# A change to a kernel

A Trainium2 kernel in Tile. Each change is traced through the code before it is run; then its result is given, and at the end why.

## The inputs

From the reference program:

~~~python
D_MODEL = 1024
BATCH = 1
SEQ = 1024
DEPTH = 1
MEM_LEN = 256
N_MIXERS = 4
GROUP_WIDTH = D_MODEL // N_MIXERS
DIL_HEADS = 4
DIL_HEAD_DIM = GROUP_WIDTH // DIL_HEADS
DIL_BRANCHES = ((128, 1), (512, 4), (2048, 16))
ATTN_BLOCK = 128
RET_HEADS = 4
RET_DK = GROUP_WIDTH // RET_HEADS
RET_DV = GROUP_WIDTH // RET_HEADS
RET_CHUNK = 128
GLA_HEADS = 4
GLA_DV = GROUP_WIDTH // GLA_HEADS
GLA_DK = GLA_DV // 2
GLA_GATE_RANK = 16
GLA_TAU = 16.0
GLA_CHUNK = 64
S5_CH = 16
S5_GROUPS = GROUP_WIDTH // S5_CH
S5_STATE = 64
S5_DT_MIN = 1e-3
S5_DT_MAX = 1e-1
MEM_HEADS = 4
MEM_HEAD_DIM = D_MODEL // MEM_HEADS
D_FF = (8 * D_MODEL + 767) // 768 * 256
DEEPNORM_ALPHA = (2 * DEPTH) ** 0.25
DEEPNORM_BETA = (8 * DEPTH) ** -0.25
LN_EPS = 1e-5
NEG_INF = -1e30
D_IN = sum(IN_SIZES)
kernel_name = 'hybrid_dilated_ret_gla_s5_block'
_first_inputs = setup_inputs
_narrow_inputs = setup_inputs
~~~

The reference program's inputs, by name, type and shape:

~~~text
x: float32 [1, 1024, 1024]
mem: float32 [1, 256, 1024]
w_in: float32 [1, 1024, 2832]
ret_gn_g: float32 [1, 256]
gla_w_gate: float32 [1, 16, 128]
gla_b_gate: float32 [1, 128]
gla_gn_g: float32 [1, 256]
s5_a_re: float32 [1, 16, 64]
s5_a_im: float32 [1, 16, 64]
s5_log_dt: float32 [1, 16]
s5_b_re: float32 [1, 16, 64, 16]
s5_b_im: float32 [1, 16, 64, 16]
s5_c_re: float32 [1, 16, 16, 64]
s5_c_im: float32 [1, 16, 16, 64]
s5_d: float32 [1, 16, 16]
s5_w_glu: float32 [1, 256, 256]
s5_b_glu: float32 [1, 256]
w_mix_out: float32 [1, 1024, 1024]
ln_mix_g: float32 [1, 1024]
ln_mix_b: float32 [1, 1024]
w_mem_q: float32 [1, 1024, 1024]
w_mem_kv: float32 [1, 1024, 2048]
w_mem_o: float32 [1, 1024, 1024]
ln_mem_g: float32 [1, 1024]
ln_mem_b: float32 [1, 1024]
w_ff_gate: float32 [1, 1024, 2816]
w_ff_up: float32 [1, 1024, 2816]
w_ff_down: float32 [1, 2816, 1024]
ln_ff_g: float32 [1, 1024]
ln_ff_b: float32 [1, 1024]
~~~

## The kernel

This version passes the check below. Parts that the changes do not touch are left out, as marked.

~~~python
import math
from contextlib import ExitStack
import numpy as np
import concourse.bass as bass
import concourse.tile as tile
from concourse import mybir
F32 = mybir.dt.float32
F32R = mybir.dt.float32r
I32 = mybir.dt.int32
U8 = mybir.dt.uint8
BF16 = mybir.dt.bfloat16
AF = mybir.ActivationFunctionType
ALU = mybir.AluOpType
PSUM = bass.MemoryType.PSUM
P = 128
S = 1024
NT = S // P
D = 1024
KC = D // P
DFF = 2816
NFF = DFF // P
ALPHA = 2.0 ** 0.25
EPS = 1e-5
WCH = 1024
C4 = 37
NPAIR = NFF // 2
NFIRST = 3
HV = ("A11", "A12", "A22", "S1", "S2", "S3", "S4")
SUW = 1024 + 3 * P
class Kernel:
    def __init__(self, ctx, tc, a):
        self.tc, self.nc, self.a, self.es = tc, tc.nc, a, ctx
        self.c4 = ctx.enter_context(tc.tile_pool(name="c4", bufs=C4))
        self.cst = ctx.enter_context(tc.tile_pool(name="cst", bufs=1))
        self.sp = ctx.enter_context(tc.tile_pool(name="sp", bufs=4))
        self.wp = ctx.enter_context(tc.tile_pool(name="wp", bufs=1))
        self.psx = ctx.enter_context(ExitStack())
        self.ps = self.psx.enter_context(tc.tile_pool(name="ps", bufs=2, space=PSUM))
        dr = ctx.enter_context(tc.tile_pool(name="ydr", bufs=1, space=bass.MemoryType.DRAM))
        self.ydr = [dr.tile([P, 1024], F32, tag=f"ydr{k}", name=f"ydr{k}") for k in range(9)]
        self.sur = [dr.tile([P, SUW], F32, tag=f"sur{k}", name=f"sur{k}") for k in range(2)]
        dt = lambda n, w: dr.tile([P, w], F32, tag=n, name=n)
# ... lines 43 to 55 left out
    def pin(self, i):
        if self.pinned and self.pe is not None:
            self.order(i, self.pe)
        self.pe = i
        return i
    def mm(self, *a, **k):
        return self.pin(self.nc.tensor.matmul(*a, **k))
    def tp(self, out, in_):
        return self.pin(self.nc.tensor.transpose(out, in_, self.ident))
    def bank(self, s, n=512):
        return self.ps.tile([P, n], F32, tag="ps", name=self.nm(s))
    def tr(self, s):
        return self.ps.tile([P, 4, P], F32, tag="tr", name=self.nm(s))
    def two(self, s):
        return self.ps.tile([P, 1024], F32, tag="pd", name=self.nm(s))
    def next_w(self, ahead=3):
        while self.wq and len(self.wi) <= ahead:
            self.wi.append(self.loadw(*self.wq.pop(0)))
        return self.wi.pop(0)
    def item(self, name, gen, srcs):
        self.items.append((name, gen, srcs))
        self.wq += [q if isinstance(q, tuple) else (q,) for q in srcs]
    def fill(self, limit):
        while True:
            if self.fg is None:
                if self.fi > limit:
                    return None
                self.fg = self.items[self.fi][1]
            try:
                return next(self.fg)
            except StopIteration:
                self.fg = None
                self.fi += 1
    def weave(self, mixer, limit, rate=1.0):
        at = {it[0]: i for i, it in enumerate(self.items)}
# ... lines 91 to 104 left out
    def nm(self, s):
        self.n += 1
        return f"{s}{self.n}"
    def const(self, name, shape, dt=F32, pool=None):
        t = (pool or self.cst).tile(shape, dt, tag=name, name=self.nm(name))
        self.nc.sync.dma_start(t, self.a[name])
        return t
    def big(self, s, dt=F32):
        t = self.c4.tile([P, 1024], dt, tag="c4", name=self.nm(s))
        i = self.nc.gpsimd.memset(t[:, 0:2].bitcast(F32), 0.0)
        if self.touch is not None:
            self.order(i, self.touch)
        self.touch = i
        return t
    def half(self, s, dt=F32):
        return self.sp.tile([P, 512], dt, tag="t2", name=self.nm(s))
    def small(self, s, shape, dt=F32, bufs=4):
        return self.sp.tile(shape, dt, tag=s, name=self.nm(s), bufs=bufs)
    def split(self, hi, lo, src):
        return (self.nc.scalar.copy(out=hi, in_=src),
                self.nc.vector.tensor_tensor(out=lo, in0=src, in1=hi.bitcast(F32), op=ALU.subtract))
    def split_all(self, parts):
        for hi, lo, src in parts:
            self.nc.scalar.copy(out=hi, in_=src)
        for hi, lo, src in parts:
            self.last = self.nc.vector.tensor_tensor(out=lo, in0=src, in1=hi.bitcast(F32), op=ALU.subtract)
    def loadw(self, src, n=1024):
        raw = self.wp.tile([P, WCH], F32, tag="wraw", name=self.nm("wraw"), bufs=3)
        load = self.nc.sync.dma_start(raw[:, :n], src)
        hi = self.wp.tile([P, WCH], F32R, tag="whi", name=self.nm("whi"), bufs=4)
        lo = self.wp.tile([P, WCH], F32R, tag="wlo", name=self.nm("wlo"), bufs=4)
        self.last_load = (load, *self.split(hi[:, :n], lo[:, :n], raw[:, :n]))
        return hi[:, :n], lo[:, :n]
    def gate(self, ins, anchor):
        self.tc.add_manual_dep(ins.ins, anchor.ins.name, mybir.DependencyInfo(
            mybir.DependencyClass.Sync, mybir.DependencyReason.DATA), reason="late")
        return ins
    def order(self, ins, before):
        self.tc.add_manual_dep(ins.ins, before.ins.name, mybir.DependencyInfo(
            mybir.DependencyClass.NoSync, mybir.DependencyReason.DATA), reason="order")
        return ins
    def mm3(self, out, l, r, start, stop, **k):
        mm = self.mm
        mm(out, l[0], r[0], start=start, stop=False, **k)
        mm(out, l[0], r[1], start=False, stop=False, **k)
        mm(out, l[1], r[0], start=False, stop=stop, **k)
    def copy(self, out, in_):
        self.alt ^= 1
        if self.alt:
            return self.nc.scalar.copy(out=out, in_=in_)
        return self.nc.vector.tensor_copy(out, in_)
# ... lines 156 to 183 left out
    def bcast_row(self, name):
        t = self.big(name)
        self.gate(self.nc.sync.dma_start(t, self.a[name]), self.last)
        return t
    def residual(self, x, sl, i, ps, scale):
        if i == 0:
            self.acc[id(x)] = self.small("lnacc", [P, 8], bufs=9)
        a = self.acc[id(x)]
        return self.nc.vector.scalar_tensor_tensor(out=x[:, sl], in0=x[:, sl], scalar=scale, in1=ps, op0=ALU.mult,
                                                   op1=ALU.add, accum_out=a[:, i:i + 1])
    def layer_norm(self, x, g, b, n):
        nc = self.nc
        m = self.small("lnm", [P, 1])
        nc.vector.tensor_reduce(out=m, in_=self.acc.pop(id(x))[:, :n], axis=mybir.AxisListType.X, op=ALU.add)
        nc.vector.tensor_scalar(out=m, in0=m, scalar1=-1.0 / D, scalar2=None, op0=ALU.mult)
        sq = self.half("sq").bitcast(BF16)
        v = self.small("lnv", [P, 1])
        nc.scalar.activation(out=sq, in_=x, func=AF.Square, bias=m, scale=1.0, accum_out=v)
        nc.vector.tensor_scalar(out=v, in0=v, scalar1=1.0 / D, scalar2=EPS, op0=ALU.mult, op1=ALU.add)
        rs = self.rsqrt(v, 1, "ln")
        nc.vector.scalar_tensor_tensor(out=x, in0=x, scalar=m, in1=g, op0=ALU.add, op1=ALU.mult)
        nc.vector.scalar_tensor_tensor(out=x, in0=x, scalar=rs, in1=b, op0=ALU.mult, op1=ALU.add)
# ... lines 206 to 232 left out
    def transpose_x(self, x, dst, tt):
        c0 = (tt % 4) * P
        for q in range(2):
            ps = self.tr("xt")
            for k in range(4):
                kk = 4 * q + k
                self.tp(ps[:, k, :], x[:, kk * P:(kk + 1) * P])
            self.split_all([[d[2 * q + kp].rearrange("p (k t) -> p k t", k=2)[:, :, c0:c0 + P] for d in dst]
                            + [ps[:, 2 * kp:2 * kp + 2, :]] for kp in range(2)])
    def new_xT(self, s, ks=range(4)):
        return [{k: self.big(s, F32R) for k in ks} for _ in range(2)]
    @staticmethod
    def kT(xT, k):
        return [x[k // 2][:, (k % 2) * 512:(k % 2) * 512 + 512] for x in xT]
    def mem_load(self):
        m = [[], []]
        for i in range(2):
            raw = self.wp.tile([P, WCH], F32, tag="wraw", name=self.nm("wraw"), bufs=3)
            self.gate(self.nc.sync.dma_start(raw[:, :1024], self.a["memT"][i]), self.last)
            hi, lo = self.big("memh", F32R), self.big("meml", F32R)
            self.split(hi, lo, raw[:, :1024])
            m[0].append(hi)
            m[1].append(lo)
        self.memT = m
# ... lines 257 to 281 left out
    def load_y(self, k):
        raw = self.big("yraw")
        self.gate(self.nc.sync.dma_start(raw, self.ydr[k]), self.late)
        return raw
    def mix_pre(self, hf, anchor):
        raw = [self.big("yraw") for _ in range(2)]
        for k in range(4, 8):
            self.gate(self.nc.sync.dma_start(raw[k // 2 - 2][:, (k % 2) * 512:(k % 2) * 512 + 512],
                                             self.ydr[k][:, hf * 512:(hf + 1) * 512]), anchor)
        self.yT.append(self.new_xT("yT", (2, 3)))
        for k in range(2):
            self.split(self.yT[hf][0][2 + k], self.yT[hf][1][2 + k], raw[k])
    def y_lhs(self, k, tt):
        return [x[:, (tt % 4) * P:(tt % 4 + 1) * P] for x in self.kT(self.yT[tt // 4], k)]
    def mix_part(self, tt, c, w, ks, scale, acc):
        ps = self.bank("mx")
        for k in ks:
# ... lines 299 to 309 left out
    def fill_mixcd(self):
        self.X = []
        for tt in range(NT):
            self.X.append(self.big("X"))
            self.gate(self.nc.sync.dma_start(self.X[tt], self.a["x"][tt]), self.last)
        for c in range(2):
            w = [self.next_w() for _ in range(2)]
            for tt in range(NT):
                yield from self.mix_part(tt, c, w, range(4, 8), ALPHA, False)
# ... lines 319 to 342 left out
    def fill_q(self, hf, h):
        xT = self.x1T[hf]
        q = self.t[f"q{hf}{h}"] = [self.big("q", F32R) for _ in range(2)]
        ps = self.two("q")
        for f in range(2):
            w = self.next_w()
            for k in range(KC):
                self.mm3(ps[:, f * 512:(f + 1) * 512], [x[:, k * P:(k + 1) * P] for x in w], self.kT(xT, k),
                         k == 0, k == KC - 1)
                if f == 1 and k == KC - 1:
                    self.split_all([[x[:, c:c + 512] for x in (*q, ps)] for c in (0, 512)])
                yield 0.65
# ... lines 355 to 357 left out
        ps = [pp[t // 2][:, t % 2, :] for t in range(4)]
# ... lines 359 to 375 left out
    def mem_turn(self, pm):
        pT = [self.big("pT", F32R) for _ in range(2)]
        ps = [self.tr("pt") for _ in range(2)]
        for mt in range(2):
            for t in range(4):
                self.tp(ps[mt][:, t, :], pm[:, t, mt * P:(mt + 1) * P])
        for mt in range(2):
            sl = slice(mt * 512, (mt + 1) * 512)
            self.split(pT[0][:, sl], pT[1][:, sl], ps[mt].rearrange("p a b -> p (a b)"))
        return pT
    def mem_pv(self, pT, h):
        o = [self.big("oT", F32R) for _ in range(2)]
        ps = self.two("pv")
        ps = [ps[:, :512], ps[:, 512:]]
        for dt in range(2):
            for mt in range(2):
                c = h * 256 + dt * P
                self.mm3(ps[dt], [self.V[i][mt][:, c:c + P] for i in range(2)],
                         [x[:, mt * 512:(mt + 1) * 512] for x in pT], mt == 0, mt == 1)
        self.split_all([[x[:, dt * 512:(dt + 1) * 512] for x in o] + [ps[dt]] for dt in range(2)])
        return o
    def mem_heads(self, hf):
# ... lines 398 to 401 left out
        yield f"q{hf}1"
        def scores(h):
            pm[h] = self.mem_scores(self.t.pop(f"q{hf}{h}"), h)
        scores(0)
        yield 6.0
        pT = self.mem_turn(pm.pop(0))
# ... lines 408 to 412 left out
        pT = self.mem_turn(pm.pop(1))
# ... lines 414 to 417 left out
        pT = self.mem_turn(pm.pop(2))
# ... lines 419 to 424 left out
        w, ps = [self.next_w() for _ in range(4)], self.two("wo")
# ... lines 426 to 429 left out
        pT = self.mem_turn(pm.pop(3))
# ... lines 431 to 436 left out
    def xt_new(self, hf):
        if hf:
            self.x1T[1] = self.new_xT("xT")
        else:
            self.xr, self.xv = {}, {}
    def xt(self, t):
        if self.xr is None:
            self.transpose_x(self.X[t], self.x1T[t // 4], t)
        else:
            self.x2_turn(t)
    def x2_turn(self, t):
        th, c0 = t // 4, (t % 4) * P
# ... lines 449 to 460 left out
    def x2_version(self, name, src):
        v = self.xv[name] = [[self.big("xv", F32R) for _ in range(2)] for _ in range(2)]
        for kp in range(2):
            self.split(v[0][kp], v[1][kp], src[kp])
# ... lines 465 to 479 left out
    def o_part(self, ps, oT, w, t, ks):
        for k in ks:
            lhs = [oT[i][k // 2][:, (k % 2) * 512 + t * P:(k % 2) * 512 + t * P + P] for i in range(2)]
            r = [x[:, (k % 2) * 512:(k % 2) * 512 + 512] for x in w[k // 2]]
            self.mm3(ps[:, t * 512:(t + 1) * 512], lhs, r, k == 0, k == KC - 1)
# ... lines 485 to 525 left out
        for hf in range(2):
# ... lines 527 to 535 left out
    def down_sums(self, i):
        nc = self.nc
        raw = [self.big("dw") for _ in range(2)]
        for r, f in zip(raw, (i, i + NPAIR)):
            nc.sync.dma_start(r, self.a["w_down"][f])
        (b11, b12), (b21, b22) = [(q[:, :512], q[:, 512:]) for q in raw]
        for n, o, x, y in (("T1", b11, b12, b11), ("T3", b12, b22, b12), ("T2", b22, b22, b11), ("T4", b21, b21, b22)):
            nc.gpsimd.tensor_tensor(out=o, in0=x, in1=y, op=ALU.subtract)
            nc.sync.dma_start(self.tdr[i][n], o)
    def versions(self, *raws):
        hi = self.wp.tile([P, WCH], F32R, tag="whi", name=self.nm("whi"), bufs=4)
        lo = self.wp.tile([P, WCH], F32R, tag="wlo", name=self.nm("wlo"), bufs=4)
        for c, raw in zip((0, 512), raws) if len(raws) > 1 else ((0, raws[0]),):
            n = raw.shape[-1]
            self.split(hi[:, c:c + n], lo[:, c:c + n], raw)
        return hi, lo
    def gu_stream(self):
        nc, g = self.nc, self.nc.gpsimd
        wt = lambda: self.wp.tile([P, WCH], F32, tag="wraw", name=self.nm("wraw"), bufs=3)
        def load(t, i, q):
            nc.sync.dma_start(t, self.a["w_gu"][i, q])
            return t
        def sub(o, x, y, op=ALU.subtract):
            g.tensor_tensor(out=o, in0=x, in1=y, op=op)
# ... lines 560 to 582 left out
    def more_v(self, n):
        while len(self.vi) < n:
            v = next(self.vs, None)
            if v is None:
                break
            self.vi.append(v)
    def next_v(self, ahead=2):
        self.more_v(ahead + 1)
        return self.vi.pop(0)
    def gu_prod(self, ps, name, start):
        w, x = self.next_v(), self.xv[name]
        for m in range(2):
            for k in range(4):
                c = m * 512 + k * P
                self.mm3(ps[m], [q[:, c:c + P] for q in w], [q[k // 2][:, (k % 2) * 512:(k % 2) * 512 + 512] for q in x],
                         start and k == 0, k == 3, skip_group_check=True)
            yield m
# ... lines 600 to 612 left out
    def gu_rest(self, i, e1, h):
# ... lines 614 to 616 left out
        H = lambda t, m: t[:, m * 512:m * 512 + 512]
        tt = lambda e, o, x, y, op=ALU.add: e.tensor_tensor(out=o, in0=x, in1=y, op=op)
        def finish(t, m, src):
            tt(v, H(t, m), src[m], H(t, m))
            if m == 0:
                nc.scalar.activation(out=H(t, 0), in_=H(t, 0), func=AF.Silu)
            else:
                tt(v, H(t, 0), H(t, 0), H(t, 1), ALU.mult)
# ... lines 625 to 634 left out
        st = lambda n, t: nc.sync.dma_start(d[n], t)
# ... lines 636 to 649 left out
    def down_raw(self, i, an, bn):
        nc, r = self.nc, self.wp.tile([P, WCH], F32, tag="wraw", name=self.nm("wraw"), bufs=3)
        nc.sync.dma_start(r[:, :512], self.hdr[i][an])
        b = self.tdr[i][bn] if bn[0] == "T" else self.a["w_down"][i + (bn[1] == "2") * NPAIR][
            :, (bn[2] == "2") * 512:(bn[2] == "2") * 512 + 512]
        nc.sync.dma_start(r[:, 512:], b)
        return r
    def down_stream(self, names):
        for an, bn in names:
            for i in range(NPAIR):
                yield self.versions(self.down_raw(i, an, bn))
    def ffn(self, out):
# ... lines 662 to 664 left out
        self.ps = self.psx.enter_context(self.tc.tile_pool(name="pf", bufs=8, space=PSUM, reuse_waits="tile"))
        self.bank = lambda s: self.ps.tile([P, 512], F32, tag="b", name=self.nm(s))
# ... lines 667 to 670 left out
        def mid():
            self.xt(7)
            self.g0 = [self.big(n) for n in ("gr", "gr", "gs", "gs")]
            self.x2_sums()
# ... lines 675 to 684 left out
        def more_x(ts):
            for t in ts:
                self.X.append(self.big("X"))
                nc.sync.dma_start(self.X[t], self.xdr[t])
# ... lines 689 to 693 left out
        def keep(i):
            raw = self.down_raw(i, "A22", "T4")
            kept.append([self.big("dv", F32R) for _ in range(2)])
            self.split(*kept[-1], raw)
        def add(x, sl, ps, scale):
            nc.vector.scalar_tensor_tensor(out=x[:, sl], in0=x[:, sl], scalar=scale, in1=ps, op0=ALU.mult, op1=ALU.add)
        def product(ps, start, evict, ahead=()):
            for i in range(NPAIR):
                w = self.next_v()
                if i in ahead:
                    keep(len(kept))
                for j in range(4):
                    self.mm3(ps[j], [q[:, j * P:(j + 1) * P] for q in w], [q[:, 512:] for q in w],
                             start and i == 0, i == NPAIR - 1, skip_group_check=True)
                    if i == NPAIR - 1:
                        evict(j, ps[j])
        def low(j, ps):
            self.residual(X[j], hs[1], 1, ps, 1.0)
            self.last_norm(j, g, b, out, hs)
        def high(j, ps):
            self.residual(X[4 + j], hs[1], 0, ps, 1.0)
            add(X[4 + j], hs[0], ps, ALPHA)
        r, ac = [[self.bank(n) for _ in range(4)] for n in ("dr", "da")]
        product(r, True, lambda j, ps: add(X[j], hs[0], ps, ALPHA))
        product(ac, True, lambda j, ps: self.residual(X[j], hs[0], 0, ps, 1.0))
        more_x(range(4, 8))
        product(ac, False, lambda j, ps: add(X[j], hs[1], ps, ALPHA), (1, 4, 7, 10))
        r = [self.bank("dr") for _ in range(4)]
        product(r, True, lambda j, ps: add(X[4 + j], hs[1], ps, ALPHA), (1, 4, 7, 10))
        product(r, False, low, (2, 5, 8))
        product(ac, False, high)
        for j in range(4):
            ps = self.bank("dn")
# ... lines 727 to 730 left out
    def load_xk(self, k, eng):
# ... lines 732 to 734 left out
        for hf in range(2):
            sl = slice(hf * 512, (hf + 1) * 512)
            i = (eng.dma_start(raw[:, sl], self.a["xT"][k][:, sl]), nc.scalar.copy(out=self.xh[k][:, sl], in_=raw[:, sl]),
                 nc.vector.tensor_tensor(
                     out=self.xl[k][:, sl], in0=raw[:, sl], in1=self.xh[k][:, sl].bitcast(F32), op=ALU.subtract))
# ... lines 740 to 744 left out
    def chain(self, ins):
        if self.prev is not None:
            for i, e in zip(ins, self.prev):
                self.order(i, e)
        self.prev = ins
    def xm(self, k, sl):
        return [self.xh[k][:, sl], self.xl[k][:, sl]]
    def proj_first(self):
        self.xh, self.xl = [None] * KC, [None] * KC
        self.prev, self.w0 = None, []
        self.pinned = True
        acc = [self.two("p0"), self.two("p0"), [self.bank("p0"), self.bank("p0")]]
        acc = [[a[:, :512], a[:, 512:]] for a in acc[:2]] + acc[2:]
        warm = self.tr("warm").rearrange("p a b -> p (a b)")
        for _ in range(4):
            self.mm(warm[:, :256], self.zero[:, :P], self.zero[:, :256], start=True, stop=True)
        w0 = self.a["w_p0"]
        self.wq += [(w0[0][:, :384], 384), (w0[0][:, 384:], 384)] + [(w0[kp], 768) for kp in range(1, 4)]
# ... lines 763 to 774 left out
                for f in range(3):
                    for hf in range(2):
                        c = (k % 2 * 384 if k >= 2 else 0) + f * P
                        self.mm3(acc[f][hf], [x[:, c:c + P] for x in w],
                                 self.xm(k, slice(hf * 512, (hf + 1) * 512)), k == 0, k == KC - 1)
            self.s5_setup()
        self.su = []
        for f in range(2):
            t = self.big("su")
            for hf in range(2):
                o = t.rearrange("p (s c) -> p s c", c=P)[:, :, hf * 64:(hf + 1) * 64]
                self.nc.scalar.copy(out=o, in_=acc[f][hf].rearrange("p (c s) -> p s c", s=8))
            self.su.append(t)
            self.nc.sync.dma_start(self.sur[f][:, 3 * P:], t)
        t = self.big("gq")
        for hf in range(2):
            self.last = self.nc.scalar.copy(out=t[:, hf * 512:(hf + 1) * 512], in_=acc[2][hf])
        self.nc.sync.dma_start(self.ydr[8], t)
    def ev_q(self, name):
        t = [None, None]
        self.t[name] = t
        def evac(hf, ps):
            if hf == 0:
                t[:] = [self.big("q", F32R) for _ in range(2)]
            sl, r = slice(hf * 512, (hf + 1) * 512), [slice(0, 64), slice(64, 128)]
            self.split_all([[t[h][r[h], sl], t[h][r[1 - h], sl], ps[r[h]]] for h in range(2)])
        return evac
    def ev_k(self, name):
        res = [None, None, None]
        self.t[name] = res
        def evac(hf, ps):
            if hf == 0:
                for h in range(3):
                    res[h] = self.big("k", F32R)
            sl = slice(hf * 512, (hf + 1) * 512)
            r = [slice(0, 64), slice(64, 128)]
            for h in range(2):
                self.nc.scalar.copy(out=res[h][r[1 - h], sl], in_=ps[r[h]])
            self.split_all([[res[h][r[h], sl], res[2][r[h], sl], ps[r[h]]] for h in range(2)])
        return evac
    def ev_fm(self, name, i):
        def evac(hf, ps):
            if hf == 0:
                self.t.setdefault(name, {})[i] = self.big(name)
            self.last = self.copy(self.t[name][i][:, hf * 512:(hf + 1) * 512], ps)
        return evac
    def fill_fm(self, evacs, pre=None):
        if pre:
            pre()
        for evac in evacs:
            w = self.next_w()
            for hf in range(2):
                ps = self.bank("fm")
                for k in range(KC):
                    self.mm3(ps, [x[:, k * P:(k + 1) * P] for x in w], self.xm(k, slice(hf * 512, (hf + 1) * 512)),
                             k == 0, k == KC - 1)
                    if k == KC - 1:
                        evac(hf, ps)
                    yield 0.65
    def fill_v(self, name, n):
        c = 4 if n == 256 else 3
        w = [self.next_w() for _ in range(-(-KC // c))]
        out = []
        for tt in range(NT):
            if tt % 4 == 0:
                out.append(self.pre.pop(0) if self.pre else self.big(name))
            ps = self.bank(name, n)
            for k in range(KC):
                self.mm3(ps, self.xm(k, slice(tt * P, (tt + 1) * P)),
                         [x[:, (k % c) * n:(k % c + 1) * n] for x in w[k // c]], k == 0, k == KC - 1)
                if k == KC - 1:
                    o = out[tt // 4][:, (tt % 4) * 256:(tt % 4 + 1) * 256]
                    if n > 256:
                        self.last = self.nc.scalar.copy(out=o, in_=ps[:, :256])
                        self.nc.scalar.copy(out=self.glow[:, tt, :], in_=ps[:, 256:])
                    else:
                        self.last = self.centred(o, ps)
                    self.t[name] = [out[q // 4][:, (q % 4) * 256:(q % 4 + 1) * 256] for q in range(tt + 1)]
                yield 0.34
    def centred(self, out, src):
        nc = self.nc
        m = self.small("vm", [P, 4])
        g = lambda q: q.rearrange("p (h e) -> p h e", h=4)
        nc.vector.tensor_reduce(out=m, in_=g(src), axis=mybir.AxisListType.X, op=ALU.add)
        nc.vector.tensor_scalar(out=m, in0=m, scalar1=-1.0 / 64, scalar2=None, op0=ALU.mult)
        return nc.vector.tensor_tensor(out=g(out), in0=g(src), in1=m.unsqueeze(2).to_broadcast([P, 4, 64]), op=ALU.add)
    def dilated(self, f):
        nc = self.nc
        yield from ("dv", f"q{f}", f"k{f}")
        q, k, v = self.t[f"q{f}"], self.t[f"k{f}"], self.t["dv"]
        Z = []
        for h in range(2):
            z = self.big("Z")
            nc.sync.dma_start(z, self.a["dil_bias"][2 * f + h])
            Z.append(z)
        pb, tb = [self.big("dp") for _ in range(2)], [self.big("dpT") for _ in range(3)]
        y = self.big("ya")
        st, l, o, rl = {}, {}, {}, {}
        def scores(j):
            i, h = j // 2, j % 2
            n = (i + 1) * P
            if h == 0:
                l[i] = self.small("dl", [P, 2])
            s = st[j] = self.two("ds")
            for c0 in range(0, n, 512):
                c1 = min(n, c0 + 512)
                r, qt = slice(64 * h, 64 * h + 64), slice(i * P, (i + 1) * P)
                self.mm(s[:, c0:c1], q[h][:, qt], k[h][:, c0:c1], start=True, stop=False)
                self.mm(s[:, c0:c1], q[h][r, qt], k[2][r, c0:c1], start=False, stop=True)
            p = pb[j % 2]
            m = self.small("dm", [P, 1])
            nc.vector.tensor_tensor_reduce(out=p[:, :n], in0=s[:, :n], in1=Z[h][:, 1024 - n:],
                                           scale=0.125, scalar=-3e38, op0=ALU.add, op1=ALU.max, accum_out=m)
            nc.vector.tensor_scalar(out=m, in0=m, scalar1=-1.0, scalar2=None, op0=ALU.mult)
            nc.scalar.activation(out=p[:, :n], in_=p[:, :n], func=AF.Exp, bias=m, scale=1.0,
                                 accum_out=l[i][:, h:h + 1])
        def turn(j):
            i = j // 2
            p, pT, t = pb[j % 2], tb[j % 3], st.pop(j)
            for b in range(i + 1):
                self.tp(t[:, b * P:(b + 1) * P], p[:, b * P:(b + 1) * P])
            n = (i + 1) * P
            for c0 in range(0, n, 512):
                c1 = min(n, c0 + 512)
                self.copy(pT[:, c0:c1], t[:, c0:c1])
        def values(i):
            if i % 4 == 0:
                o[i // 4], rl[i // 4] = self.tr("do"), self.half("drl")
            for b in range(i + 1):
                for h in range(2):
                    hh = 2 * f + h
                    self.mm(o[i // 4][64 * h:64 * h + 64, i % 4, :], v[b][:, hh * 64:(hh + 1) * 64],
                            tb[(2 * i + h) % 3][:, b * P:(b + 1) * P], start=b == 0, stop=b == i, tile_position=(0, 64 * h))
            nc.vector.reciprocal(out=l[i], in_=l[i])
            nc.vector.tensor_copy(rl[i // 4][:, (i % 4) * P:(i % 4 + 1) * P].rearrange("p (h e) -> p h e", h=2),
                                  l[i].unsqueeze(2).to_broadcast([P, 2, 64]))
        def back(q):
            t, r = self.tr("dy"), self.half("dr")
            for i in range(4):
                self.tp(t[:, i, :], rl[q][:, i * P:(i + 1) * P])
            flat = lambda x: x.rearrange("p a b -> p (a b)")
            nc.scalar.copy(out=r, in_=flat(t))
            nc.vector.tensor_tensor(out=y[:, q * 512:(q + 1) * 512], in0=flat(o[q]), in1=r, op=ALU.mult)
        scores(0)
        scores(1)
        yield 4.45
        for j in range(17):
            if j < 16:
                turn(j)
            if j and j % 2 == 0:
                values(j // 2 - 1)
            if j == 8 or j == 16:
                back(j // 8 - 1)
            yield 1.9
            if j + 2 < 16:
                scores(j + 2)
        self.spill(f, [y])
    def silu_gate(self, g, gn):
        nc = self.nc
        for f in range(2):
            for hf in range(2):
                x = g[f][:, hf * 512:(hf + 1) * 512]
                t = self.half("gate")
                nc.scalar.activation(out=t, in_=x, func=AF.Tanh, scale=0.5)
                nc.vector.scalar_tensor_tensor(out=x, in0=t, scalar=1.0, in1=x, op0=ALU.add, op1=ALU.mult)
                nc.vector.tensor_scalar(out=x, in0=x, scalar1=gn[:, f:f + 1], scalar2=0.5, op0=ALU.mult, op1=ALU.mult)
        return g
    def head_turn(self, s):
        x = self.half("oT").rearrange("p (z a n) -> p z a n", z=2, a=2)[:, 0]
        self.nc.scalar.copy(out=x, in_=s[:, :, 256:384])
        return x
    def head_part(self, tt, oT, view, xo):
        nc = self.nc
        src = self.tr("ob")[:, :2, :]
        for a in range(2):
            self.tp(src[:, a, :], oT[:, a, :])
        if tt % 4 == 0:
            xo[tt // 4] = self.big("ho"), self.small("hnv", [P, 16])
            self.hsq = self.big("hsq")
        x, v = xo[tt // 4]
        sl = slice((tt % 4) * 256, (tt % 4 + 1) * 256)
        last = nc.scalar.copy(out=view(x[:, sl]), in_=src)
        sq = self.hsq[:, sl]
        nc.scalar.activation(out=view(sq), in_=src, func=AF.Square)
        nc.vector.tensor_reduce(out=v[:, (tt % 4) * 4:(tt % 4) * 4 + 4], in_=sq.rearrange("p (g e) -> p g e", e=64),
                                axis=mybir.AxisListType.X, op=ALU.add)
        return last
    def head_norm(self, x, v, scale=None):
        nc = self.nc
        x3 = x.rearrange("p (g e) -> p g e", e=64)
        b16 = lambda q: q.unsqueeze(2).to_broadcast([P, 16, 64])
        g4 = lambda q: q.rearrange("p (t h) -> p t h", h=4)
        s4 = lambda q: q.unsqueeze(1).to_broadcast([P, 4, 4])
        if scale is not None:
            nc.vector.tensor_tensor(out=g4(v), in0=g4(v), in1=s4(scale[1]), op=ALU.mult)
        nc.vector.tensor_scalar(out=v, in0=v, scalar1=1.0 / 64, scalar2=EPS, op0=ALU.mult, op1=ALU.add)
        rs = self.rsqrt(v, 16, "hn")
        if scale is not None:
            nc.vector.tensor_tensor(out=g4(rs), in0=g4(rs), in1=s4(scale[0]), op=ALU.mult)
        return nc.vector.tensor_tensor(out=x3, in0=x3, in1=b16(rs), op=ALU.mult)
    def head_out(self, x, gate, y, hf):
        sl = slice(hf * 512, (hf + 1) * 512)
        for f in range(2):
            t = self.tr("hy")
            for i in range(4):
                c = i * 256 + f * P
                self.tp(t[:, i, :], x[:, c:c + P])
            i = self.nc.vector.tensor_tensor(out=y[f][:, sl], in0=t.rearrange("p a b -> p (a b)"), in1=gate[f][:, sl],
                                             op=ALU.mult)
        return i
    def retention(self):
# ... lines 986 to 991 left out
        R = self.big("R")
        self.gate(nc.gpsimd.memset(R[:, :128], 0.0), self.last)
        kdt = [self.big("kdt") for _ in range(2)]
        yield 2.5
        U = self.two("rU")
        def keys(tt):
            t = self.tr("rk")
            for f in range(2):
                self.tp(t[:, f, :], k[f][:, tt * P:(tt + 1) * P])
            nc.vector.tensor_tensor(out=kdt[tt // 4][:, (tt % 4) * 256:(tt % 4 + 1) * 256].rearrange("p (h d) -> p h d", h=4),
                                    in0=t[:, :2, :].rearrange("p a (b d) -> p (a b) d", b=2),
                                    in1=kd.unsqueeze(2).to_broadcast([P, 4, 64]), op=ALU.mult)
        keys(0)
        yield 1.0
        for tt in range(NT - 1):
# ... lines 1007 to 1009 left out
            for h in range(4):
                c = tt * P + (h // 2) * 64
                self.mm(U[64 * (h % 2):64 * (h % 2) + 64, c:c + 64], o[:, h * 64:(h + 1) * 64],
                        v[tt][:, h * 64:(h + 1) * 64], start=True, stop=True)
            yield 0.7
        for tt in range(NT - 1):
# ... lines 1016 to 1026 left out
        y = [self.big("yb") for _ in range(2)]
        st, xo = {}, {}
        def scores(tt):
            sl = slice(tt * P, (tt + 1) * P)
            s = self.two("rs").rearrange("p (a n) -> p a n", a=2)
            for h in range(4):
                r = slice(64 * (h % 2), 64 * (h % 2) + 64)
                c = (h // 2) * P
                self.mm(s[:, h % 2, c:c + P], k[h // 2][r, sl], q[h // 2][r, sl], start=True, stop=True)
            w = self.half("rw")
            nc.vector.tensor_tensor(out=w.rearrange("p (a n) -> p a n", a=2), in0=s[:, :, :256],
                                    in1=dec[:, :512].rearrange("p (a n) -> p a n", a=2), op=ALU.mult)
            st[tt] = s, w
        def values(tt):
            sl = slice(tt * P, (tt + 1) * P)
            s, w = st.pop(tt)
            for i in range(2 if tt else 1):
                for h in range(4):
                    a, j = h % 2, h // 2
                    r, c = slice(64 * a, 64 * a + 64), (a * 2 + j) * P
                    o, z = s[64 * j:64 * j + 64, a, 256:384], tt * P + j * 64
                    if i:
                        self.mm(o, R[r, z:z + 64], q[j][r, sl], start=False, stop=True, tile_position=(64 * a, 64 * j))
                    else:
                        self.mm(o, v[tt][:, h * 64:(h + 1) * 64], w[:, c:c + P], start=True, stop=tt == 0,
                                tile_position=(0, 64 * j))
            st[tt] = self.head_turn(s)
        def back(tt):
            self.late = self.head_part(tt, st.pop(tt), lambda o: o.rearrange("p (j a e) -> p a j e", j=2, a=2), xo)
            if tt % 4 == 3:
                return self.head_norm(*xo[tt // 4], sc)
# ... lines 1058 to 1075 left out
    def gla(self):
# ... lines 1077 to 1134 left out
        U = self.two("gU")
        R = self.big("gR")
# ... lines 1137 to 1155 left out
        st, xo = {}, {}
        def scores(tt):
            sl = slice(tt * P, (tt + 1) * P)
            s = self.two("gs").rearrange("p (a n) -> p a n", a=2)
            for h in range(4):
                r = slice(64 * (h // 2), 64 * (h // 2) + 64)
                self.mm(s[:, h // 2, (h % 2) * P:(h % 2 + 1) * P], ke[r, sl], qi[h % 2][r, sl], start=True, stop=True)
            w = att[:, (tt % 2) * 512:(tt % 2) * 512 + 512]
            nc.vector.copy_predicated(out=w.rearrange("p (a n) -> p a n", a=2),
                                      mask=self.gla_mask.rearrange("p (a n) -> p a n", a=2), data=s[:, :, :256])
            st[tt] = s, w
        def values(tt):
            s, w = st.pop(tt)
            for h in range(4):
                a, j = h // 2, h % 2
                self.mm(s[64 * j:64 * j + 64, a, 256:384], v[tt][:, h * 64:(h + 1) * 64], w[:, h * P:(h + 1) * P],
                        start=True, stop=False, tile_position=(0, 64 * j))
            for e in range(2):
                for h in range(4):
                    a, j = h // 2, h % 2
                    r, c = slice(64 * a, 64 * a + 64), (2 * tt + e) * 64
                    self.mm(s[64 * j:64 * j + 64, a, 256 + 64 * e:320 + 64 * e], R[r, c:c + 64], qi[j][r, c:c + 64],
                            start=False, stop=e == 1, tile_position=(64 * a, 64 * j))
            st[tt] = self.head_turn(s)
        def back(tt):
            self.head_part(tt, st.pop(tt), lambda o: o.rearrange("p (a c) -> p a c", a=2), xo)
            if tt % 4 == 3:
                self.head_norm(*xo[tt // 4])
# ... lines 1184 to 1200 left out
    def exp_precise(self, x, n, s):
# ... lines 1202 to 1205 left out
        M = 12582912.0
# ... lines 1207 to 1233 left out
    def s5_setup(self):
# ... lines 1235 to 1237 left out
        def t(q, *sh):
            if q in keep:
                return self.small("s5" + q, [P] + list(sh), bufs=1)
            if len(sh) == 1:
                return self.cv(sh[0])
            return self.cv(sh[0] * sh[1]).rearrange("p (a b) -> p a b", b=sh[1])
        are, aim, dt = self.s5a[:, 0:8], self.s5a[:, 8:16], t("dt", 8)
        M = 12582912.0
# ... lines 1246 to 1251 left out
        c1 = 6.28125
# ... lines 1253 to 1300 left out
        c0 = self.big("s5k")
        self.s5k = [c0[:, 512 + 256 * i:768 + 256 * i] for i in range(2)]
        c0 = [c0[:, 256 * i:256 * i + 256].rearrange("p (a b) -> p a b", b=32) for i in range(2)]
# ... lines 1304 to 1336 left out
    def s5_tables(self, h):
# ... lines 1338 to 1362 left out
        K = self.s5k[h]
        v.tensor_copy(K, kp[:, :2, :].rearrange("p a b -> p (a b)"))
        self.s5t.append((Vw, K.rearrange("p (b a c) -> p a b c", a=4, b=2), Cp))
    def s5_rot(self, h):
        r3 = lambda q: q.rearrange("p (j c) -> p j c", c=P)
        rot, ph = self.big("s5rot"), self.big("s5ph")
        bc = lambda q: self.s5[q][:, 4 * h:4 * h + 4].unsqueeze(2).to_broadcast([P, 4, P])
        m8 = self.s5m[:, :P].unsqueeze(1).to_broadcast([P, 4, P])
        sn, cs = r3(rot[:, :512]), r3(rot[:, 512:])
        self.sincos(r3(ph[:, :512]), m8, bc("fh"), bc("fl"), sn, cs)
        return sn, cs
    def s5_delays(self, h, D):
        for jj in range(4):
            t = self.sur[h]
            for p in range(4):
                src = bass.AP(t.tensor, t.offset + 32 * jj * SUW + P * p, [[SUW, 32], [1, 1024]])
                self.nc.sync.dma_start(D[jj][32 * p:32 * p + 32], src)
# ... lines 1380 to 1391 left out
        zr, zi, ta, tb = r3(z[:, :512]), r3(z[:, 512:]), r3(zz[:, :512]), r3(zz[:, 512:])
        tt = lambda o, a, b, op: v.tensor_tensor(out=o, in0=a, in1=b, op=op)
        sr, si = r3(s[:, :512]), r3(s[:, 512:])
        def scan(o, x):
            for jj in range(4):
                r8 = self.s5["r8"][:, 4 * h + jj:4 * h + jj + 1].to_broadcast([P, P])
                v.tensor_tensor_scan(out=o[:, jj, :], data0=r8, data1=x[:, jj, :], initial=0.0,
                                     op0=ALU.mult, op1=ALU.add)
# ... lines 1400 to 1418 left out
    def s5_inner(self, K, D):
        yp = self.two("sy").rearrange("p (q a b) -> p q a b", q=2, b=P)
        for tq in range(2):
            for dd in range(tq + 1):
                for jj in range(4):
                    a = 4 * (tq - dd)
                    self.mm(yp[32 * jj:32 * jj + 32, tq], K[:, jj, dd, :], D[jj][:, a:a + 4, :],
                            start=dd == 0, stop=False, tile_position=(0, 32 * jj))
        return yp
    def s5_outer(self, h, yp, Cp, X):
# ... lines 1429 to 1432 left out
        for tq in range(2):
            for t in range(4):
                for i in range(2):
                    for jj in range(4):
                        self.mm(yp[32 * jj:32 * jj + 32, tq, t, :], C4[i][:, jj, 4 * tq + t, :], X[i][:, jj, :],
                                start=False, stop=i == 1 and t == 3, tile_position=(0, 32 * jj))
        for tq in range(2):
            sl = slice(tq * 512, (tq + 1) * 512)
# ... lines 1441 to 1445 left out
            tt(u, u, yv, ALU.mult)
            nc.scalar.activation(out=u, in_=u, func=AF.Tanh, scale=0.7978845608028654)
            v.scalar_tensor_tensor(out=su[:, sl], in0=u, scalar=1.0, in1=yv, op0=ALU.add, op1=ALU.mult)
    def s5_glu(self, D):
        nc, v, g2 = self.nc, self.nc.vector, self.su
        y = D[0:2]
        for f in range(2):
            gq = D[2 + f]
            v.tensor_scalar(out=gq, in0=g2[f], scalar1=0.25, scalar2=None, op0=ALU.mult)
            ps = self.two("glu")
            for tq in range(2):
                sl = slice(tq * 512, (tq + 1) * 512)
                for k in range(2):
                    self.mm(ps[:, sl], self.wglu[:, k, f * P:(f + 1) * P], g2[k][:, sl], start=k == 0, stop=k == 1)
            for tq in range(2):
                sl = slice(tq * 512, (tq + 1) * 512)
                th = self.half("s5t")
                nc.scalar.activation(out=th, in_=ps[:, sl], func=AF.Tanh, bias=self.bglu[:, f:f + 1], scale=0.25)
                v.scalar_tensor_tensor(out=y[f].rearrange("p (c t) -> p t c", t=8)[:, 4 * tq:4 * tq + 4, :],
                                       in0=th.rearrange("p (t c) -> p t c", c=P), scalar=1.0,
                                       in1=gq[:, sl].rearrange("p (t c) -> p t c", c=P), op0=ALU.add, op1=ALU.mult)
        self.spill(6, y)
    def s5_start(self):
        nc = self.nc
        W = [self.s5_powers(self.s5["bb"], 0, 4 * h, False, [self.big("s5W") for _ in range(2)], nc.vector)
             for h in range(2)]
        C = [self.s5_powers(self.s5["c"], 8, 4 * h, True, [self.big("s5C") for _ in range(2)], nc.vector)
             for h in range(2)]
        self.s5w, self.s5t = list(zip(W, C)), []
        self.s5r = self.s5_rot(0)
        self.s5D = [self.big("s5D") for _ in range(4)]
        self.s5d3 = [d.rearrange("p (s c) -> p s c", c=P) for d in self.s5D]
    def s5_run(self):
        D = self.s5d3
# ... lines 1480 to 1498 left out
    def consts(self):
        nc = self.nc
        self.halfpi = self.small("halfpi", [P, 1], bufs=1)
        nc.vector.memset(self.halfpi, math.pi / 2)
        self.s5a = self.const("s5a", [P, 24])
# ... lines 1504 to 1511 left out
    def consts_late(self):
# ... lines 1513 to 1515 left out
        self.s5d, self.gn_ret, self.gn_gla, self.gla_b = s[:, 0:2], s[:, 4:6], s[:, 6:8], s[:, 8:9]
        self.bglu = self.small("bglu", [P, 2], bufs=1)
        nc.vector.tensor_scalar(out=self.bglu, in0=s[:, 2:4], scalar1=0.5, scalar2=None, op0=ALU.mult)
        self.wglu = self.const("w_glu", [P, 2, 256])
# ... lines 1520 to 1522 left out
        self.gla_mask = self.cst.tile([P, 512], U8, tag="gmask", name="gmask")
        nc.vector.tensor_copy(self.gla_mask, m)
        self.glow = self.cst.tile([P, NT, 16], F32, tag="glow", name="glow")
    def cv(self, n):
        if self.carve[1] + n > 1024:
            self.carve = [self.big("s5c"), 0]
        o = self.carve[1]
        self.carve[1] += n
        return self.carve[0][:, o:o + n]
    def spill(self, k, y):
        for i, t in enumerate(y):
            self.nc.sync.dma_start(self.ydr[k + i], t)
    def items_all(self):
        a = self.a
        dv = [(a["w_dv"][i][:, :min(3, KC - 3 * i) * 272], min(3, KC - 3 * i) * 272) for i in range(3)]
        fm = lambda *ix: [a["w_fm"][i] for i in ix]
        self.item("dv", self.fill_v("dv", 272), dv)
        for f in range(2):
            self.item(f"q{f}", self.fill_fm([self.ev_q(f"q{f}")]), fm(2 * f))
            self.item(f"k{f}", self.fill_fm([self.ev_k(f"k{f}")]), fm(2 * f + 1))
        self.item("gk", self.fill_fm([self.ev_fm("gk", 0)]), fm(12))
        self.item("gv", self.fill_v("gv", 256), [a["w_gv"][i] for i in range(2)])
        self.item("gog", self.fill_fm([self.ev_fm("gog", i) for i in range(2)]), fm(4, 5))
        self.item("rk", self.fill_fm([self.ev_fm("rk", i) for i in range(2)]), fm(8, 9))
        self.item("rv", self.fill_v("rv", 256), [a["w_rv"][i] for i in range(2)])
        self.item("rq", self.fill_fm([self.ev_fm("rq", i) for i in range(2)]), fm(6, 7))
        self.item("rg", self.fill_fm([self.ev_fm("rg", i) for i in range(2)], self.mem_load), fm(10, 11))
        self.item("kv", self.fill_kv(), [a["w_kT"][f] for f in range(8)]
                  + [a["w_v"][c, p] for c in range(2) for p in range(4)])
        self.item("cd", self.fill_mixcd(), [a["w_mix"][1, c, i] for c in range(2) for i in range(2)])
        self.item("ab", self.fill_mixab(), [a["w_mix"][0, c, i] for c in range(2) for i in range(2)])
    def run(self, out, only_front=False):
        self.proj_first()
        self.pre = [self.big("dv") for _ in range(2)]
        self.s5_start()
        self.items_all()
        self.weave(self.s5_run(), "k0")
        self.weave(self.dilated(0), "gv")
# ... lines 1561 to 1569 left out
        self.ffn(out)
def chunks_k(w, c0, n, ks):
    return np.concatenate([w[k * P:(k + 1) * P, c0:c0 + n] for k in ks], axis=1)
def tables():
    f = {}
# ... lines 1575 to 1594 left out
def host(i):
# ... lines 1596 to 1633 left out
    f.update(tables())
    st = lambda q: q.reshape(8, 2, 64, -1).transpose(1, 2, 0, 3).reshape(P, -1)
    are, aim, ldt, br, bi, cr, ci = [np.asarray(i["s5_" + n])[0] for n in
                                     ("a_re", "a_im", "log_dt", "b_re", "b_im", "c_re", "c_im")]
    f["s5a"] = np.concatenate([st(are), st(aim), st(np.repeat(ldt[:, None], 64, axis=1))], axis=1)
    f["s5bc"] = np.concatenate([st(br), st(bi), st(cr.transpose(0, 2, 1)), st(ci.transpose(0, 2, 1))], axis=1)
    col = lambda n: np.asarray(i[n])[0].reshape(-1, P).T
    f["smallv"] = np.concatenate([col(n) for n in ("s5_d", "s5_b_glu", "ret_gn_g", "gla_gn_g", "gla_b_gate")], axis=1)
# ... lines 1642 to 1644 left out
def kernel(**inputs):
    import concourse.bacc as bacc
    from concourse.bass_utils import run_bass_kernel_spmd
    nc = bacc.Bacc("TRN2", target_bir_lowering=False, num_devices=1)
    arrays = host(inputs)
    a = {k: nc.dram_tensor("in_" + k, v.shape, mybir.dt.from_np(v.dtype), kind="ExternalInput").ap()
         for k, v in arrays.items()}
    out = nc.dram_tensor("out", (NT, P, D), F32, kind="ExternalOutput").ap()
    with tile.TileContext(nc, schedule_with_timeline_sim=True) as tc, ExitStack() as ctx:
        Kernel(ctx, tc, a).run(out)
    r = run_bass_kernel_spmd(nc, [{"in_" + k: v for k, v in arrays.items()}], core_ids=[0])
    return np.asarray(r.results[0]["out"]).reshape(1, S, D)
~~~

## The check

Each version is built for the chip and then run in the instruction-level simulator with its race detector on. The run must end, and the outputs must be finite and agree with the reference within bounds. A version can fail by a data race, a semaphore race, a deadlock, NaN or inf, wrong values, a read of memory that it has not written, or a refusal by the build. The simulator fills memory that was never written with NaN and refuses most reads of bytes that still belong to an earlier tile. Tile gives a tile its slot at its first write; tiles of one tag take their slots in the order in which the code first writes them, while other ready work may be reordered; a deadlock over slots is found when the kernel is built.

## Change 1, to the kernel above

~~~diff
--- before.py
+++ after.py
@@ -800,17 +800,19 @@
             self.split_all([[t[h][r[h], sl], t[h][r[1 - h], sl], ps[r[h]]] for h in range(2)])
         return evac
     def ev_k(self, name):
-        res = [None, None, None]
+        res = [None] * 4
         self.t[name] = res
         def evac(hf, ps):
             if hf == 0:
-                for h in range(3):
+                for h in range(4):
                     res[h] = self.big("k", F32R)
+                for h in range(2):
+                    self.nc.gpsimd.memset(res[2 + h][64 - 64 * h:128 - 64 * h].bitcast(F32), 0.0)
             sl = slice(hf * 512, (hf + 1) * 512)
             r = [slice(0, 64), slice(64, 128)]
             for h in range(2):
                 self.nc.scalar.copy(out=res[h][r[1 - h], sl], in_=ps[r[h]])
-            self.split_all([[res[h][r[h], sl], res[2][r[h], sl], ps[r[h]]] for h in range(2)])
+            self.split_all([[res[h][r[h], sl], res[2 + h][r[h], sl], ps[r[h]]] for h in range(2)])
         return evac
     def ev_fm(self, name, i):
         def evac(hf, ps):
@@ -878,9 +880,9 @@
             s = st[j] = self.two("ds")
             for c0 in range(0, n, 512):
                 c1 = min(n, c0 + 512)
-                r, qt = slice(64 * h, 64 * h + 64), slice(i * P, (i + 1) * P)
+                qt = slice(i * P, (i + 1) * P)
                 self.mm(s[:, c0:c1], q[h][:, qt], k[h][:, c0:c1], start=True, stop=False)
-                self.mm(s[:, c0:c1], q[h][r, qt], k[2][r, c0:c1], start=False, stop=True)
+                self.mm(s[:, c0:c1], q[h][:, qt], k[2 + h][:, c0:c1], start=False, stop=True)
             p = pb[j % 2]
             m = self.small("dm", [P, 1])
             nc.vector.tensor_tensor_reduce(out=p[:, :n], in0=s[:, :n], in1=Z[h][:, 1024 - n:],
~~~

### Trace

1. The hunks.
   - `ev_k`: `res` grows from 3 to 4 tiles of tag `c4` (pool of `C4 = 37` slots, 4 KiB each).
   - Same hunk: two GpSimd memsets zero 64 partitions of `res[2]` and `res[3]`.
   - Same hunk: the low parts go to `res[2 + h]` instead of the shared `res[2]`.
   - `dilated.scores`: the second matmul reads all 128 rows of `q[h]` and `k[2 + h]`; `r` goes away. PSUM tag `pd` is unchanged.

2. Do the zeros fall on the right rows? For h=0, `64 - 64 * h:128 - 64 * h` is 64:128, and `r[0]` is 0:64. For h=1 the zeros are 0:64 and `r[1]` is 64:128. The memset spans all 1024 columns and the splits fill 512 columns per `hf`. Every byte of `res[2]` and `res[3]` is written before `scores` reads it.

3. Is the arithmetic kept? `ev_q` puts q-high in `q[h][r[h]]` and q-low in the other half. The first product gives (q-high + q-low)·k-high. The second now gives q-high·k-low + q-low·0. The zeros are finite and q-low is written, so the sum equals the old one. `r` has no other use inside `scores`.

4. Are the memsets legal? GpSimd writes SBUF, start partitions 64 and 0, through an F32 view as in `big`. The earlier memset of columns 0:2 overlaps the new one on the same partitions, and Tile tracks that write after write. The Scalar and Vector writes go to the other 64 partitions. Whether the builder objects to an F32 writer of an F32R operand cannot be read here; `big` already writes such tiles through that view, though those columns are rewritten later.

5. Does `c4` have room for the extra tile? `xh` and `xl` are 16 tiles of 4 KiB. `load_xk` is left out, but 37·4 + 11·4 + 8 = 200 KiB for `c4`, `wp` and `t2` leaves no space for another 64 KiB, so they lie in `c4`. `xm` reads them in every projection, through `rg`.
   Live in `dilated(0)`: x 16, dv 2 (`self.pre`), q0 2, k0 3, `Z` 2, `pb` 2, `tb` 3, `y` 1. That is 31 before the change.
   The fill then adds q1 2 and k1 3, giving 36, and gk 1, giving 37: exactly `C4`.
   After the change: k0 4 makes 32, q1 makes 34, and k1 4 makes 38. The fourth k1 tile has no slot, even with every S5 tile gone.

6. When is that tile asked for? q1 takes 16 yields of 0.65 = 10.4. k1's first evacuation comes about 5.2 later, at 15.6. `dilated` yields 4.45 and then 1.9 per trip, so this is near j=6, with scores up to about 7 issued. The body of `weave` is left out; the pacing is read from the yields and `rate=1.0`.

7. Can a slot come free by itself? At that point q0 and k0 are read until `scores(14)` and `scores(15)`, after the yields of j=12 and j=13. dv, `tb` and `y` last longer. x and q1 are needed further on. So only the later scores can release a slot.

8. Can those scores run while k1 waits? The low split for h=1 writes `res[3]` and reads `ps`, so the first k1 bank stays held. Tag `ps` has two slots. The `hf=1` matmuls take the second bank; its evacuation also needs `res[3]`. At fill time 20.8, near j=8, gk's first matmul needs a third bank and cannot start.
   `pin` adds `self.order(i, self.pe)` for every matmul and transpose while `self.pinned` is set, and `proj_first` sets it True. With the pin in force, `scores(11)` to `scores(15)` come after that gk matmul on the tensor queue. The ring is: `res[3]` waits for k0 or q0, those wait for the late scores, the scores wait for gk, and gk waits for the bank read by the `res[3]` split.

9. Could the ring be open? If a left-out line clears `pinned` before `weave`, the late scores use `pd` and tiles already held, and could be scheduled past gk. No printed line clears it.

10. Elsewhere: in `dilated(1)` k0 is gone. 16 + 2 + 2 + 4 + 8 + gk 1 + gv 2 + gog 2 = 37, which just fits if the left-out part of `run` pairs them so.

11. Forecast: values, rows and initialisation hold. The fault met first is slot pressure, 38 `c4` tiles where 37 exist, closed into a cycle by the pinned tensor order and found at build. The remaining doubt is the hidden state of `pinned` and the exact pacing.

Verdict before the run: it deadlocks (chance of passing: 35 in 100).

### Result

The version deadlocked.

~~~text
DeadlockException: Deadlock detected!
Tile k216_1770 (needed by I-1771, InstMemset from kernel.py::114) is waiting for a slot of tag 'c4' of pool 'c4' (bufs=37); all of that tag's slots are held by Z174_1564, Z175_1567, dp176_1570, dp177_1572, dpT178_1574, dpT179_1576, dpT180_1578, dv66_626, dv67_628, k163_1491, k164_1493, k165_1495, k166_1497, k213_1764, k214_1766, k215_1768, q147_1250, q148_1252, q191_1630, q192_1632, xh15_245, xh26_312, xh38_360, xh41_390, xh44_420, xh52_463, xh55_493, xh9_227, xl10_229, xl16_247, xl27_314, xl39_362, xl42_392, xl45_422, xl53_465, xl56_495, ya181_1580.
Tile fm230_1886 (needed by I-1887, InstMatmult from kernel.py::62) is waiting for a slot of tag 'ps' of pool 'ps' (bufs=2); all of that tag's slots are held by fm207_1710, fm217_1780.
Tile wraw329_2673 (needed by I-2674, InstDMACopy from kernel.py::133) is waiting for a slot of tag 'wraw' of pool 'wp' (bufs=3); all of that tag's slots are held by wraw250_2092, wraw253_2098, wraw306_2498.
Tile whi251_2094 (needed by I-2096, InstTensorCopy from kernel.py::124) is waiting for a slot of tag 'whi' of pool 'wp' (bufs=4); all of that tag's slots are held by whi156_1382, whi188_1599, whi205_1706, whi228_1882.
If the tiles on a line above must be live at the same time, raise bufs= for their tag or give some of them another tag.
  line 1655, in kernel: with tile.TileContext(nc, schedule_with_timeline_sim=True) as tc, ExitStack() as ctx:
~~~

## Trying a fix

Steps 5 to 8 found this: `k216` is the 38th `c4` tile, and `fm207` and `fm217` hold both banks from `fm230`. A repair can free one tile before `k216`. Running `values` before `turn` makes the third `dpT` tile unnecessary, without needing more SBUF.

~~~diff
--- before.py
+++ after.py
@@ -870,5 +870,5 @@
             nc.sync.dma_start(z, self.a["dil_bias"][2 * f + h])
             Z.append(z)
-        pb, tb = [self.big("dp") for _ in range(2)], [self.big("dpT") for _ in range(3)]
+        pb, tb = [self.big("dp") for _ in range(2)], [self.big("dpT") for _ in range(2)]
         y = self.big("ya")
         st, l, o, rl = {}, {}, {}, {}
@@ -893,5 +893,5 @@
         def turn(j):
             i = j // 2
-            p, pT, t = pb[j % 2], tb[j % 3], st.pop(j)
+            p, pT, t = pb[j % 2], tb[j % 2], st.pop(j)
             for b in range(i + 1):
                 self.tp(t[:, b * P:(b + 1) * P], p[:, b * P:(b + 1) * P])
@@ -907,5 +907,5 @@
                     hh = 2 * f + h
                     self.mm(o[i // 4][64 * h:64 * h + 64, i % 4, :], v[b][:, hh * 64:(hh + 1) * 64],
-                            tb[(2 * i + h) % 3][:, b * P:(b + 1) * P], start=b == 0, stop=b == i, tile_position=(0, 64 * h))
+                            tb[h][:, b * P:(b + 1) * P], start=b == 0, stop=b == i, tile_position=(0, 64 * h))
             nc.vector.reciprocal(out=l[i], in_=l[i])
             nc.vector.tensor_copy(rl[i // 4][:, (i % 4) * P:(i % 4 + 1) * P].rearrange("p (h e) -> p h e", h=2),
@@ -922,8 +922,8 @@
         yield 4.45
         for j in range(17):
+            if j and j % 2 == 0:
+                values(j // 2 - 1)
             if j < 16:
                 turn(j)
-            if j and j % 2 == 0:
-                values(j // 2 - 1)
             if j == 8 or j == 16:
                 back(j // 8 - 1)
~~~

The fourth k1 tile becomes number 37 and fits. `gk` is number 38 and must wait, but its first evacuation is near fill time 26.0, while `scores(14)`, which releases head 0 of q0 and k0, is issued near 29.15. The gv matmul that needs the held bank comes near 31.2, so no ring closes. That margin is narrow, and the half-tile F32 memsets remain untested by the later checks. Chance of passing: 73 in 100.

The patched version passed the check.

The run confirms that one `c4` tile fewer in `dilated` lets the build finish, and that the half-tile memsets pass the check; the patched version was not run on a chip. The patch cures the fault for the check and keeps the change whole. It gives up the third `dpT` buffer: at even j the transposes and copies of `turn` now follow `values`. That gk "must wait" and the times 26.0, 29.15 and 31.2 rest on the left-out `weave`; no run showed them.

## Why change 1 failed

The rule is the message's, all slots of a tag held, with `bufs=C4` from the code. Such a wait becomes a deadlock when the last reads that would free a slot are ordered behind work that needs it; the message prints waits for slots, not the edge that `pin` adds. Before the change the code of `pin` was the same, but three `k` tiles per pair gave 36 live tiles, and 37 with gk.

On a chip. The build stops while the instructions are being ordered, so no program exists and nothing reaches a chip.

The trace in hindsight. The forecast was right. Step 5 decided it with "k1 4 makes 38", and step 8 closed the ring. Step 4 is loose by the printed code: Scalar writes only `res[h]`, and the only writes to `res[2 + h]` besides the memsets are the Vector ones. Step 6 rests on the left-out `weave`, and step 8's "`scores(11)` to `scores(15)`" on its pacing: by the printed yields the wait of j=8 runs to 4.45 + 9·1.9 = 21.55, past 20.8, so `scores(10)` may be behind gk too. The first result settles the placement of `xh` and `xl` in `c4`, and makes it likely that `pinned` was still set, step 9's doubt. The pass of the patched version answers step 4's question for this check: the builder accepts the F32 memsets of F32R operands. Step 10 named no fault and rests on the left-out part of `run`.

To carry over. When a change adds a tile per item to a shared tag, count the live tiles at the point where the next item's tiles are first written, and see whether the instructions that would free a slot are ordered behind work that waits for it.
